# A change to a kernel

A Trainium2 kernel in raw Bass. Each change is traced through the code before it is run; then its result is given, and at the end why.

## The inputs

From the reference program:

~~~python
D_MODEL = 1024
BATCH = 1
SEQ = 256
DEPTH = 1
SSD_INNER = D_MODEL
SSD_HEAD_DIM = 64
SSD_HEADS = SSD_INNER // SSD_HEAD_DIM
SSD_GROUPS = 4
SSD_STATE = 128
SSD_CHUNK = 128
SSD_CONV = 4
SSD_BC = SSD_GROUPS * SSD_STATE
SSD_CONV_CH = SSD_INNER + 2 * SSD_BC
DT_MIN = 0.001
DT_MAX = 0.1
ATT_HEAD_DIM = 64
ATT_HEADS = D_MODEL // 128
ATT_INNER = ATT_HEADS * ATT_HEAD_DIM
Q_BLOCK = 128
N_GROUPS = 4
EXPERTS_PER_GROUP = 4
N_EXPERTS = N_GROUPS * EXPERTS_PER_GROUP
TOP_K = 2
EXPERT_FF = D_MODEL // 2
IN_SIZES = (SSD_INNER, SSD_CONV_CH, SSD_HEADS, ATT_INNER, ATT_INNER, ATT_INNER, ATT_HEADS, D_MODEL, D_MODEL)
N_IN = sum(IN_SIZES)
N_MOD = 6
DEEPNORM_ALPHA = (2 * DEPTH) ** 0.25
DEEPNORM_BETA = (8 * DEPTH) ** -0.25
LN_EPS = 1e-5
DEPTH_2 = 2
HEAD_DIM = 64
ROPE_THETA = 10000.0
NORM_EPS = 1e-6
QUERY_BLOCK = 128
N_MEM = 256
SWA_HEADS = 8
SWA_KV_HEADS = 2
SWA_WINDOW = 128
NSA_HEADS = 8
NSA_KV_GROUPS = 2
NSA_CMP_BLOCK = 32
NSA_CMP_STRIDE = 16
NSA_SEL_BLOCK = 64
def setup_inputs(seed=0):
    out = dict(first_inputs(seed))
    for name, value in second_inputs(seed + 1).items():
        if name != "x":
            out[name + "_2"] = value
    return out
def setup_inputs(seed=0):
    import zlib
    import numpy as np
    out = dict(_drawn_inputs(seed))
    spreads = {}
    factors = {'b_mod': 3.553,
     'conv_b': 5.441,
     'd_skip': 3.688,
     'ssd_norm_w': 4.55,
     'b_router_group': 6.046,
     'b_router_expert': 8.0,
     'swa_sinks_2': 3.651,
     'nsa_pe_k_2': 8.0,
     'mla_q_norm_2': 3.851,
     'norm_xattn_2': 3.464}
    for name, (base, spread) in spreads.items():
        noise = np.random.default_rng([zlib.crc32(name.encode()), seed]).standard_normal(out[name].shape)
        drawn = base * np.exp(spread * noise) if base else spread * noise
        out[name] = jnp.asarray(drawn.astype(out[name].dtype))
    for name, factor in factors.items():
        out[name] = (out[name] * factor).astype(out[name].dtype)
    return out
~~~

## The kernel

This version passes the check below. Parts that the changes do not touch are left out, as marked.

~~~python
from contextlib import ExitStack
import numpy as np
import concourse.bass as bass
from concourse import mybir
F32 = mybir.dt.float32
I32 = mybir.dt.int32
ALU = mybir.AluOpType
ACT = mybir.ActivationFunctionType
AX_X = mybir.AxisListType.X
P = 128
SEQ = 256
TB = SEQ // P
D = 1024
KD = D // P
HALF = 512
# ... lines 16 to 23 left out
OFF_Z, OFF_XBC, OFF_DT, OFF_Q, OFF_K, OFF_V, OFF_F, OFF_GS, OFF_GA = (
    int(v) for v in np.cumsum([0, D, CONV_TILES * P, SSD_HEADS, 512, 512, 512, FOX_HEADS, D]))
N_GROUPS, PER_GROUP = 4, 4
# ... lines 27 to 32 stand in the diff
CMP_BLOCK, CMP_STRIDE = 32, 16
N_CMP = (SEQ - CMP_BLOCK) // CMP_STRIDE + 1
CMP = N_CMP + 1
MLA_Q, MLA_KV, MLA_QK, MLA_ROPE = 384, 256, 96, 32
XH, XD = 4, 128
D_FF = 2816
KFF = D_FF // P
# ... lines 40 to 42 left out
IN_AT = [C_AQ, C_AK, C_BQ, C_KC, C_KW, (C_KW + C_G) // 2, C_G]
SLOTS = 3
SLOT = KD * HALF
# ... lines 46 to 54 stand in the diff
        uses = self.uses[self.part]
        assert name not in uses, name
        uses.append(name)
        return self.start[self.part] + rnd * self.per[self.part] + len(uses) - 1
    def end(self, rounds):
        n = len(self.uses[self.part])
        assert rounds == 1 or n == self.per[self.part], (self.part, n, self.per[self.part])
        self.total += rounds * n
    def nth(self, part, name, rnd=0):
        return self.start[part] + rnd * self.per[part] + self.uses[part].index(name) + 1
class Steps:
    def __init__(self, eng, sem):
        self.eng, self.sem, self.base, self.n, self.rnd, self.per = eng, sem, 0, 0, 0, 0
    def begin(self, rnd, per):
        self.n, self.rnd, self.per = 0, rnd, per
    def done(self, ins):
        ins.then_inc(self.sem, 1)
        self.n += 1
    def settle(self):
        self.eng.wait_ge(self.sem, self.base + self.rnd * self.per + self.n)
    def end(self, rounds=1):
        assert rounds == 1 or self.n == self.per, (self.n, self.per)
        self.base += rounds * self.n
        self.n, self.rnd, self.per = 0, 0, 0
class Named:
    def __init__(self, sem, **parts):
        self.sem, self.parts, self.start, total = sem, {}, {}, 0
        for part, (rounds, names) in parts.items():
            self.parts[part], self.start[part] = names, total
            total += rounds * len(names)
        self.total = total
    def at(self, part, name, rnd=0):
        names = self.parts[part]
        return self.start[part] + rnd * len(names) + names.index(name) + 1
# ... lines 89 to 95 stand in the diff
                + [f"gu{i}" for i in range(KFF // 2)] + [f"fd{i}" for i in range(6)])
FOX_STEPS = [("fox", pp, qb) for pp in range(2) for qb in range(TB)]
# ... lines 98 to 109 left out
ROUND = float(1.5 * 2 ** 23)
TURN = (6.28125, float(np.float32(2 * np.pi - 6.28125) // 2 ** -21 * 2 ** -21))
TURN = (*TURN, float(np.float32(2 * np.pi - TURN[0] - TURN[1])))
# ... lines 113 to 120 stand in the diff
        per = [0] * SLOTS
        for j, name in enumerate(names):
            per[(at + j) % SLOTS] += 16 * PIECES.get(name, 1) * (name != "unused")
        seen = [0] * SLOTS
        for j, name in enumerate(names):
            s = (at + j) % SLOTS
            seen[s] += 16 * PIECES.get(name, 1) * (name != "unused")
            place[part, name] = (s, landed[s] + seen[s], per[s])
        landed = [a + rounds * b for a, b in zip(landed, per)]
# ... lines 130 to 136 stand in the diff
    with ExitStack() as ctx, nc.allow_non_contiguous_dma(reason="small vectors turned onto partitions"):
        def sb(name, shape, dt=F32):
            return ctx.enter_context(nc.sbuf_tensor(name, shape, dt))
        def sem(name):
            return ctx.enter_context(nc.semaphore(name))
        ring = sb("ring", [P, SLOTS, SLOT])
        x_rows = sb("x_rows", [P, TB, D])
        h_rows = sb("h_rows", [P, TB, D])
        h_t = sb("h_t", [P, KD, SEQ])
        ident = sb("ident", [P, P])
        tri = sb("tri", [P, SEQ])
# ... lines 148 to 168 left out
        route_b = sb("route_b", [P, N_GROUPS + N_EXPERTS])
        rt = sb("rt", [P, TB, N_GROUPS + N_EXPERTS])
        rt_s = sb("rt_s", [P, 24, TB, PER_GROUP])
# ... lines 172 to 177 stand in the diff
        var_in = sb("var_in", [P, TB])
        rstd = sb("rstd", [P, TB])
# ... lines 180 to 193 left out
        def view(at, *shape):
            n = int(np.prod(shape))
            assert at + n <= ARENA, (at, shape)
            v = arena[:, at:at + n]
            if len(shape) == 2:
                v = v.rearrange("p (a b) -> p a b", b=shape[1])
            elif len(shape) == 3:
                v = v.rearrange("p (a b c) -> p a b c", b=shape[1], c=shape[2])
            return v
        at = 0
        mod = view(at, 6, D)
        xs = view(at, TB, SSD_HEADS, SSD_P)
        at += 6 * D
# ... lines 207 to 215 stand in the diff
        conv_tanh = view(at, CONV_TILES, SEQ)
        decay = view(at, TB * SSD_GROUPS, SSD_R, P)
# ... lines 218 to 221 left out
        resid = view(at, TB, D)
# ... lines 223 to 239 left out
        at = 0
# ... lines 241 to 278 left out
        at = S_AT + 3072
# ... lines 280 to 283 left out
        def bank(name, first, n):
            ap = ctx.enter_context(nc.psum_tensor(f"ps_{name}", [P, n * HALF], F32))
            return Bank(ap, sem(f"{name}_full"), sem(f"{name}_free"))
        G0, G1 = bank("g0", 0, 1), bank("g1", 1, 1)
# ... lines 288 to 293 stand in the diff
        consts = sem("consts")
        stored = sem("stored")
# ... lines 296 to 299 left out
        sums_exp, forget_ready = sem("sums_exp"), sem("forget_ready")
        seg_exp, seg_cut, decay_ready = sem("seg_exp"), sem("seg_cut"), sem("decay_ready")
# ... lines 302 to 307 stand in the diff
        squares = Named(sem("squares"), first=(1, ["gy"]), layer=(LAYERS, norms), last=(1, ["out"]))
        var_ready = Named(sem("var_ready"), first=(1, ["h", "gy", "ln1", "h2"]), mid=(1, ["ln2"]), layer=(LAYERS, norms), last=(1, ["out"]))
        rstd_ready = Named(sem("rstd_ready"), first=(1, ["h", "gy", "ln1", "h2"]), mid=(1, ["ln2"]), layer=(LAYERS, norms), last=(1, ["out"]))
# ... lines 311 to 313 left out
        masked = Named(sem("scores_masked"), first=(1, [step_tag(s) for s in FOX_STEPS]), layer=(LAYERS, [step_tag(s) for s in LAYER_STEPS]))
        probs = Named(sem("probs_ready"), first=(1, [step_tag(s) for s in FOX_STEPS]), layer=(LAYERS, [step_tag(s) for s in LAYER_STEPS]))
# ... lines 316 to 320 left out
        used = {}
        def chunk(eng, part, name, rnd=0):
            slot, count, per = PLACE[part, name]
            eng.wait_ge(landed[slot], count + rnd * per)
            return ring[:, slot, :]
        def keys(w, k, n):
            return w[:, 0:k * n].rearrange("p (k n) -> p k n", n=n)
        block = ctx.enter_context(nc.Block())
        @block.tensor
        def _(pe):
            def claim(b, name, rnd=0):
                v = b.turn(name, rnd)
# ... lines 333 to 339 stand in the diff
                for n, b in BANKS.items():
                    b.end(rounds)
            def turned(part, tag, n, rnd=0):
# ... lines 343 to 377 left out
            def score_step(part, step, q, kk, rnd=0):
                kind, pp, qb = step
# ... lines 380 to 382 left out
                for i in range(4):
                    half, pr = divmod(i, 2)
# ... lines 385 to 440 left out
            pe.wait_ge(rows.sem, rows.at("first", "h"))
# ... lines 442 to 467 left out
            for r in range(4):
                tb, half = divmod(r, 2)
# ... lines 470 to 496 left out
            for c in range(TB):
# ... lines 498 to 504 left out
                ins.then_inc(PT.full, 1)
# ... lines 506 to 510 left out
            pe.wait_ge(rows.sem, rows.at("first", "gy"))
# ... lines 512 to 515 left out
            pe.wait_ge(rows.sem, rows.at("first", "mg"))
            turn_rows("mg", [lambda tb, k=k: gate_att[:, tb, k * P:(k + 1) * P] for k in range(KD)])
            turned("first", "mg", 4)
            for name in ["o0", "o1"]:
                product_rows("first", name, name, h_t, keys(chunk(pe, "first", name), KD, HALF), KD, 0, HALF)
            pe.wait_ge(rows.sem, rows.at("first", "h2"))
            turn_rows("h2", [lambda tb, k=k: h_rows[:, tb, k * P:(k + 1) * P] for k in range(KD)])
# ... lines 523 to 559 stand in the diff
                pe.wait_ge(in_layer, 16 * 11 + l * (16 * 11))
                pe.transpose(X.ap[:, 0:G_END], stage[0:G_END, :], ident[0:G_END, 0:G_END]).then_inc(X.full, 1)
                pe.wait_ge(rows.sem, rows.at("layer", "mix", l))
# ... lines 563 to 570 left out
                pe.wait_ge(rows.sem, rows.at("layer", "lat", l))
# ... lines 572 to 582 left out
                pe.wait_ge(rows.sem, rows.at("layer", "twice", l))
                turn_rows("nsc", [pair(kc_twice, 0, i) for i in range(4)], l)
                pe.wait_ge(rows.sem, rows.at("layer", "swa", l))
# ... lines 586 to 589 left out
                pe.wait_ge(rows.sem, rows.at("layer", "nsa", l))
# ... lines 591 to 595 left out
                pe.wait_ge(rows.sem, rows.at("layer", "blk", l))
# ... lines 597 to 602 left out
                pe.wait_ge(rows.sem, rows.at("layer", "hcv", l))
# ... lines 604 to 621 left out
                    pe.wait_ge(probs.sem, probs.at("layer", tag, l))
# ... lines 623 to 633 left out
                pe.wait_ge(rows.sem, rows.at("layer", "mk", l))
# ... lines 635 to 640 left out
                        pe.wait_ge(rows.sem, rows.at("layer", "ob", l))
# ... lines 642 to 646 left out
                pe.wait_ge(rows.sem, rows.at("layer", "merged", l))
# ... lines 648 to 651 left out
                pe.wait_ge(rows.sem, rows.at("layer", "mem", l))
# ... lines 653 to 656 left out
                pe.wait_ge(rows.sem, rows.at("layer", "xattn", l))
# ... lines 658 to 667 left out
                pe.wait_ge(rows.sem, rows.at("layer", "ffn", l))
# ... lines 669 to 674 left out
                for c in range(6):
                    w = keys(chunk(pe, "layer", f"fd{c}", l), KF, D)
                    for k in range(4 * c, min(4 * c + 4, KFF)):
                        if k % 2 == 0:
                            pe.wait_ge(G1.free, G1.nth("layer", f"gu{k // 2}", l))
# ... lines 680 to 691 left out
        def _(sync):
            last = [None] * SLOTS
# ... lines 694 to 702 stand in the diff
                    if name == "dtf":
                        return [cols(t["w_in"][0], OFF_DT, SSD_HEADS), cols(t["w_in"][0], OFF_F, FOX_HEADS)]
# ... lines 705 to 728 left out
            def load(part, name, rnd=0):
                slot, before = PLACE[part, name][0], last[PLACE[part, name][0]]
                if before:
                    where, use = used[before[0], before[1]]
                    if isinstance(where, Bank):
                        sync.wait_ge(where.full, where.nth(before[0], use, before[2]))
                    else:
                        sync.wait_ge(where, use(before[2]))
                pieces = sources(part, name, rnd)
                if name == "cmp":
                    dst = ring[:, slot, 0:2 * 16 * HD].rearrange("p (v j n) -> p v j n", v=2, j=16)
                    dsts = [dst[:, 0], dst[:, 1]]
                elif part == "layer" and name in PAIRED:
                    dst = ring[:, slot, :].rearrange("p (k r f d) -> p k f r d", k=KD, f=2, d=HD)
                    src = pieces[0].rearrange("p k (f r d) -> p k f r d", f=2, d=HD)
                    dsts, pieces = ([v[:, k, f] for k in range(KD) for f in range(2)] for v in (dst, src))
                else:
                    n = sum(s.shape[2] for s in pieces)
                    dst = ring[:, slot, 0:pieces[0].shape[1] * n].rearrange("p (k n) -> p k n", n=n)
                    at_n = np.cumsum([0] + [s.shape[2] for s in pieces])
                    dsts = [dst[:, :, int(at_n[j]):int(at_n[j + 1])] for j in range(len(pieces))]
                for d, s in zip(dsts, pieces):
                    sync.dma_start(d, s).then_inc(landed[slot], 16)
# ... lines 752 to 765 stand in the diff
            sync.wait_ge(out_ready, 1)
            sync.dma_start(out[0].rearrange("(b p) n -> p b n", p=P), h_rows[:, :, :]).then_inc(stored, 16)
            sync.wait_ge(stored, 16)
        @block.gpsimd
        def _(pool):
# ... lines 771 to 799 left out
            pool.sem_inc(consts, 1)
# ... lines 801 to 817 left out
        def _(act):
# ... lines 819 to 872 left out
            for i in range(4):
                take("first", f"xbc{i}", lambda j, i=i: xbc_pad[:, 4 * i + 2 * j:4 * i + 2 * j + 2, CONV_K - 1:])
                if i == 0:
                    act.wait_ge(sp_abs, 1)
                    act.activation(a_log_b[:, :], a_log_b[:, :], ACT.Exp)
                    act.activation(sp[:, 1], sp[:, 1], ACT.Exp, scale=-1.0).then_inc(sp_exp, 1)
# ... lines 879 to 886 left out
            for i in range(2):
                for tb, b in enumerate(G):
                    act.wait_ge(b.full, b.nth("first", f"z{i}"))
                    act.activation(z_silu[:, tb, i * HALF:(i + 1) * HALF], b.ap[:, :], ACT.Tanh, scale=0.5).then_inc(z_tanhed, 1)
# ... lines 891 to 896 left out
            act.wait_ge(X.free, X.nth("first", "sums"))
# ... lines 898 to 900 left out
            act.activation(b_rows[:, :, :], O.ap[:, :].rearrange("p (g n) -> p g n", n=SSD_N), ACT.Copy).then_inc(O.free, 1)
# ... lines 902 to 905 left out
            act.activation(states[:, :, :], S.ap[:, :].rearrange("p (g n) -> p g n", n=SSD_R * SSD_P), ACT.Copy).then_inc(S.free, 1)
# ... lines 907 to 911 left out
            copy_turned("first", "h2", 4, lambda r: h_t[:, 2 * r:2 * r + 2, :])
            act.wait_ge(route_in, 1)
# ... lines 914 to 923 stand in the diff
                    act.dma_start(stage[lo:lo + n, :], t[name][l].rearrange("(t p) -> t p", p=P)).then_inc(in_layer, 16)
                for lo, name in ((G_PEK, "nsa_pe_k_2"), (G_PEV, "nsa_pe_v_2")):
# ... lines 926 to 929 left out
                act.wait_ge(x_ready.sem, x_ready.start["layer"] + l)
# ... lines 931 to 936 left out
                act.wait_ge(var_ready.sem, var_ready.at("layer", "qn", l))
                square_rows("layer", "kvn", lambda tb: proj[:, tb, C_KV:C_KR], lambda tb: lat[:, tb, MLA_Q:], l)
                act.activation(branch_g[:, :, :], proj[:, :, C_BG:C_QA], ACT.Tanh, scale=0.5).then_inc(bg_tanhed, 1)
# ... lines 940 to 956 left out
                act.wait_ge(X.full, X.nth("layer", "cmph", l))
                act.activation(cmp_h[:, 0:2].rearrange("p v g n -> p (v g n)"), X.ap[0:HD, 0:4 * CMP], ACT.Tanh, scale=0.5).then_inc(cmp_tanhed, 1)
                for qb in range(TB):
                    tag = f"cmp0{qb}"
                    n = masked.parts["layer"].index(tag)
                    act.wait_ge(masked.sem, masked.at("layer", tag, l))
                    act.activation(scores[:, n % 2, 0, 0:P], scores[:, n % 2, 0, 0:P], ACT.Exp, scale=-1.0).then_inc(cmp_exp, 1)
# ... lines 964 to 995 left out
        def _(dve):
            st = Steps(dve, dve_steps)
            def over(v, n):
                return v.unsqueeze(2).broadcast_to([v.shape[0], v.shape[1], n])
            def across(v, n):
                return v.unsqueeze(1).broadcast_to([v.shape[0], n, v.shape[1]])
# ... lines 1002 to 1032 left out
            def mask_step(part, step, rnd=0):
                kind, pp, qb = step
                tag, nk = step_tag(step), keys_of(step)
                n = masked.parts[part].index(tag)
                scale = {"mla": MLA_QK, "x": XD}.get(kind, HD) ** -0.5
                s4 = S.ap[:, :].rearrange("p (i n) -> p i n", n=SEQ)[:, :, 0:nk]
                dst = scores[:, n % 2, :, 0:nk]
# ... lines 1040 to 1058 left out
            def finish_step(part, step, dst, rnd=0, gate=None, width=HD):
                tag = step_tag(step)
                n = masked.parts[part].index(tag)
                total, inv = den[:, n % 2, 0:4], rden[:, n % 2, 0:4]
# ... lines 1063 to 1222 left out
            for r in range(4):
                tb, half = divmod(r, 2)
# ... lines 1225 to 1259 left out
            rms_rows("first", "gy", D, LN_EPS, lambda tb: ssd_y[:, tb, :], lambda tb: ssd_y[:, tb, :]).then_inc(rows.sem, 1)
            gain_turned("first", "gy", KD, y_turned, conv_col[:, nc_:])
            for i in range(2):
                for tb, b in enumerate(G):
                    cols = slice(i * HALF, (i + 1) * HALF)
# ... lines 1265 to 1275 left out
            for i in range(2):
                for tb, b in enumerate(G):
                    cols = slice(i * HALF, (i + 1) * HALF)
                    dve.wait_ge(b.full, b.nth("first", f"o{i}"))
                    dve.scalar_tensor_tensor(resid[:, tb, cols], b.ap[:, :], 0.5, mod[:, 2, cols], ALU.mult, ALU.mult).then_inc(b.free, 1)
# ... lines 1281 to 1287 left out
            scale_shift(h_rows[:, :, :], mod[:, 4, :], mod[:, 3, :]).then_inc(rows.sem, 1)
            for tb, b in enumerate(G):
                dve.wait_ge(b.full, b.nth("first", "route"))
                dve.tensor_tensor(rt[:, tb, :], b.ap[:, 0:N_GROUPS + N_EXPERTS], route_b[:, :], ALU.add).then_inc(b.free, 1)
            for b in G:
                dve.wait_ge(b.free, b.nth("first", "route"))
            def small(i):
                return rt_s[:, i]
            def one(i):
                return rt_s[:, i, :, 0]
            def do(ins):
                st.done(ins)
                st.settle()
# ... lines 1301 to 1307 left out
            dve.tensor_tensor(small(0), rt[:, :, 0:N_GROUPS], over(one(2), N_GROUPS), ALU.subtract).then_inc(route_in, 1)
# ... lines 1309 to 1312 left out
            for tb in range(TB):
                st.done(dve.tensor_reduce(rt_s[:, 9, tb, :], rt_m[:, tb, :].rearrange("p (g e) -> p e g", g=N_GROUPS), AX_X, ALU.add))
            st.settle()
            first_best(small(9), 10, 13)
# ... lines 1317 to 1322 stand in the diff
            do(dve.tensor_tensor(one(16), one(16), one(3), ALU.mult))
            do(dve.reciprocal(one(16), one(16)))
            do(dve.tensor_scalar(one(16), one(16), 0.5, None, ALU.mult))
            do(dve.tensor_tensor(one(17), one(16), rt_s[:, 12, :, 1], ALU.mult))
            do(dve.tensor_tensor(small(18), small(13), over(one(16), PER_GROUP), ALU.mult))
            do(dve.tensor_tensor(small(19), small(15), over(one(17), PER_GROUP), ALU.mult))
            do(dve.tensor_tensor(small(18), small(18), small(19), ALU.add))
# ... lines 1330 to 1353 stand in the diff
            with dve.Fori(0, LAYERS) as l:
                st.begin(l, LAYER_DVE_STEPS)
# ... lines 1356 to 1362 left out
                dve.wait_ge(X.full, X.nth("layer", "g_col", l))
                dve.tensor_copy(g_col[:, :], X.ap[:, 0:G_END]).then_inc(X.free, 1)
                rms_rows("layer", "mix", D, RMS_EPS, lambda tb: x_rows[:, tb, :], lambda tb: h_rows[:, tb, :], l).then_inc(rows.sem, 1)
                dve.wait_ge(X.free, X.nth("layer", "g_col", l))
# ... lines 1367 to 1392 left out
                dve.wait_ge(rows.sem, rows.at("layer", "swa", l))
# ... lines 1394 to 1401 left out
                rms_rows("layer", "kvn", MLA_KV, RMS_EPS, lambda tb: proj[:, tb, C_KV:C_KR], lambda tb: lat[:, tb, MLA_Q:], l).then_inc(rows.sem, 1)
# ... lines 1403 to 1407 left out
                dve.wait_ge(rows.sem, rows.at("layer", "nsa", l))
# ... lines 1409 to 1426 left out
                for v in range(2):
                    for half in range(2):
                        lanes = slice(HD * half, HD * half + HD)
# ... lines 1430 to 1474 left out
                for qb in range(TB):
                    dve.wait_ge(O.full, O.nth("layer", f"cmp0{qb}", l))
                    g0 = branch_g[:, qb, :].rearrange("p (h b) -> p h b", b=3)[:, :, 0]
                    dve.tensor_tensor(o_b[:, qb, :].rearrange("p (h d) -> p h d", d=HD), O.ap[:, :].rearrange("p (h d) -> p h d", d=HD),
                                      over(g0, HD), ALU.mult).then_inc(O.free, 1)
# ... lines 1480 to 1483 left out
                attention("layer", WIN_STEPS, crossed(o_b), l, branch(2), end=rows.sem)
                attention("layer", MLA_STEPS, lambda s: o_c[:, s[2], s[1] * SEQ:(s[1] + 1) * SEQ].rearrange("p (i d) -> p i d", d=HD), l)
                for j, name in enumerate("abc"):
                    for half in range(2):
                        for tb, b in enumerate(G):
                            m = merged[:, tb, half * HALF:(half + 1) * HALF]
                            g = gate_t[:, tb, j * D + half * HALF:j * D + (half + 1) * HALF]
                            dve.wait_ge(b.full, b.nth("layer", f"br{name}{half}", l))
                            dve.scalar_tensor_tensor(m if j == 0 else g, g, 1.0, b.ap[:, :], ALU.add, ALU.mult).then_inc(b.free, 1)
                            if j:
                                dve.wait_ge(b.free, b.nth("layer", f"br{name}{half}", l))
# ... lines 1495 to 1500 left out
                rms_rows("layer", "mem", D, RMS_EPS, lambda tb: mem_rows[:, tb, :], lambda tb: mem_rows[:, tb, :], l).then_inc(rows.sem, 1)
# ... lines 1502 to 1507 left out
                rms_rows("layer", "xattn", D, RMS_EPS, lambda tb: x_rows[:, tb, :], lambda tb: h_rows[:, tb, :], l).then_inc(rows.sem, 1)
                gain_turned("layer", "hx", KD, h_t, g_col[:, G_XATTN:], l)
                attention("layer", X_STEPS, lambda s: o_a[:, s[2], :].rearrange("p (i d) -> p i d", d=XD), l, None, XD)
                for half in range(2):
                    for tb, b in enumerate(G):
                        x = x_rows[:, tb, half * HALF:(half + 1) * HALF]
                        dve.wait_ge(b.full, b.nth("layer", f"xo{half}", l))
                        dve.tensor_tensor(x, b.ap[:, :], x, ALU.add).then_inc(b.free, 1)
# ... lines 1516 to 1522 stand in the diff
                    dve.tensor_tensor(ff_t[:, 2 * c:2 * c + 2, :].rearrange("p k n -> p (k n)"), ff_tmp[:, 2 + c % 2, :], G1.ap[:, :], ALU.mult)\
                        .then_inc(G1.free, 1)
# ... lines 1525 to 1530 left out
                dve.sem_inc(x_ready.sem, 1)
                st.settle()
            st.end(LAYERS)
            rms_rows("last", "out", D, RMS_EPS, lambda tb: x_rows[:, tb, :], lambda tb: h_rows[:, tb, :]).then_inc(last_rows, 1)
            dve.wait_ge(last_rows, 1)
            dve.wait_ge(in_ln, 16 * 5)
            dve.tensor_tensor(h_rows[:, :, :], h_rows[:, :, :], across(x_gain, TB), ALU.mult).then_inc(out_ready, 1)
# ... lines 1538 to 1561 left out
~~~

## The check

Each version is built for the chip and then run in the instruction-level simulator with its race detector on. The run must end, and the outputs must be finite and agree with the reference within bounds. A version can fail by a data race, a semaphore race, a deadlock, NaN or inf, wrong values, a read of memory that it has not written, or a refusal by the build. The simulator fills memory that was never written with NaN and refuses most reads of bytes that still belong to an earlier tile.

## Change 1, to the kernel above

~~~diff
--- before.py
+++ after.py
@@ -27,6 +27,10 @@
 N_EXPERTS = N_GROUPS * PER_GROUP
 FF = D // 2
 KF = FF // P
+SLOT_TOKENS = P // 2
+PAIRS = N_EXPERTS // 2
+ROUNDS = SEQ // SLOT_TOKENS
+PICKS = ROUNDS * N_EXPERTS + 2
 ALPHA = float(2.0 ** 0.25)
 LAYERS = 2
 HEADS, HD = 8, 64
@@ -46,9 +50,9 @@
 G_MIX, G_XATTN, G_MEM, G_FFN, G_QN, G_KVN, G_PEK, G_PEV, G_END = (
     int(v) for v in np.cumsum([0, KD, KD, KD, KD, MLA_Q // P, MLA_KV // P, 16, 16]))
 class Bank:
-    def __init__(self, ap, full, free):
+    def __init__(self, ap, full, free, given=0):
         self.ap, self.full, self.free = ap, full, free
-        self.start, self.per, self.uses, self.total = {}, {}, {}, 0
+        self.start, self.per, self.uses, self.total = {}, {}, {}, given
     def begin(self, part, per_round):
         self.part, self.start[part], self.per[part], self.uses[part] = part, self.total, per_round, []
     def turn(self, name, rnd=0):
@@ -89,7 +93,7 @@
 MOD_CHUNKS = [f"mod{i}" for i in range(6 * D // HALF)]
 FIRST_CHUNKS = (MOD_CHUNKS + ["dtf"] + [f"xbc{i}" for i in range(4)] + ["q", "k", "v", "z0", "z1", "ga0", "ga1",
                 "gs0", "gs1", "att", "so0", "so1", "o0", "o1"])
-EXPERT_CHUNKS = ["gate", "up", "down"]
+PAIR_CHUNKS = ["gate0", "up0", "gate1", "up1", "down0", "down1"]
 GATE_CHUNKS = [f"g{i}" for i in range(6)]
 LAYER_CHUNKS = ([f"in{i}" for i in range(6)] + ["g0", "qb", "kvb", "g1", "g2", "g3", "g4", "cmp", "g5"]
                 + ["bra", "brb", "brc", "out0", "out1", "memk", "memv", "xq", "xo"]
@@ -113,8 +117,8 @@
 PI_IN = 3.1415925
 ARENA = 31100
 PIECES = {"in0": 2 * KD, "in2": 2 * KD, "dtf": 2, "cmp": 2, **{f"gu{i}": 2 for i in range(KFF // 2)}}
-PARTS = {"first": (1, FIRST_CHUNKS), "moe": (N_EXPERTS, EXPERT_CHUNKS), "layer": (LAYERS, LAYER_CHUNKS + ["unused"])}
-assert len(PARTS["layer"][1]) % SLOTS == 0 and len(EXPERT_CHUNKS) % SLOTS == 0
+PARTS = {"first": (1, FIRST_CHUNKS), "layer": (LAYERS, LAYER_CHUNKS + ["unused"])}
+assert len(PARTS["layer"][1]) % SLOTS == 0 and len(PAIR_CHUNKS) == 2 * SLOTS
 def place_chunks():
     place, at, landed = {}, 0, [0] * SLOTS
     for part, (rounds, names) in PARTS.items():
@@ -130,7 +134,6 @@
         at += rounds * len(names)
     return place
 PLACE = place_chunks()
-MOE_USES = {"G0": 2, "G1": 2, "S": 1, "P": 1, "O": 0, "X": 0}
 LAYER_USES = {"G0": 40, "G1": 40, "S": 21, "P": 21, "O": 44, "X": 28}
 LAYER_DVE_STEPS = 132
 def two_blocks(nc, t, out):
@@ -172,6 +175,8 @@
         rt_m = sb("rt_m", [P, TB, N_EXPERTS])
         back = sb("back", [P, PER_GROUP])
         gates = sb("gates", [P, TB, N_EXPERTS])
+        rounds_f = sb("rounds_f", [P, 4])
+        rounds_i = sb("rounds_i", [1, 2], I32)
         bn = sb("bn", [P, TB, 2, 6])
         mean_var = sb("mean_var", [P, TB, 2])
         square_sum = sb("square_sum", [P, TB])
@@ -207,9 +212,18 @@
         b_mod = view(at, 1, 6 * D)
         conv = view(at, CONV_TILES, SEQ)
         ssd_y = view(at + CONV_TILES * SEQ, TB, D)
-        moe_acc = view(at, TB, D)
-        expert_t = view(at + 2 * D, 4, HALF)
-        hid_t = view(at + 4 * D, KF, SEQ)
+        pick = view(at, TB, P)
+        pick_g = view(at + SEQ, TB, P)
+        pick_t = view(at + 2 * SEQ, 1, SEQ)
+        taken_t = view(at + D, KD, P)
+        pair_y = view(at + 2 * D, 1, D)
+        expert_t = view(at + 3 * D, 4, KF * SLOT_TOKENS)
+        hid_t = view(at + 4 * D, 2, KF, SLOT_TOKENS)
+        place = view(at + 4 * D + 512, TB, PICKS)
+        gate_of = view(at + 4 * D + 768, TB, PICKS)
+        slot_row = view(at + 5 * D, 1, SLOT_TOKENS)
+        picked = view(at + 5 * D + 64, TB, N_EXPERTS)
+        load_of = view(at + 5 * D + 128, 1, N_EXPERTS)
         at += 6 * D
         PAD = SEQ + CONV_K - 1
         xbc_pad = view(at, CONV_TILES, PAD)
@@ -288,6 +302,9 @@
         S, PT = bank("s", 2, 2), bank("p", 4, 2)
         O, X = bank("o", 6, 1), bank("x", 7, 1)
         G, BANKS = (G0, G1), {"G0": G0, "G1": G1, "S": S, "P": PT, "O": O, "X": X}
+        M0, M1, MO, MX = (Bank(b.ap, sem(f"expert_{n}_full"), sem(f"expert_{n}_free"), given=1)
+                          for n, b in (("g0", G0), ("g1", G1), ("o", O), ("x", X)))
+        EXPERT_BANKS = (M0, M1, MO, MX)
         landed = [sem(f"landed{s}") for s in range(SLOTS)]
         in_x, in_small, in_ln, in_stage, in_route = (sem(n) for n in ("in_x", "in_small", "in_ln", "in_stage", "in_route"))
         in_c, in_vec = sem("in_c"), sem("in_vec")
@@ -302,6 +319,11 @@
         conv_ready, xdt_ready = sem("conv_ready"), sem("xdt_ready")
         route_in, route_out = sem("route_in"), sem("route_out")
         gate_tanhed, ff_used = sem("gate_tanhed"), sem("ff_used")
+        picked_ready, rounds_ready, sums_cleared = sem("picked_ready"), sem("rounds_ready"), sem("sums_cleared")
+        expert_landed = [sem(f"expert_landed{s}") for s in range(SLOTS)]
+        expert_used = sem("expert_used")
+        pick_ready, pick_g_ready = sem("pick_ready"), sem("pick_g_ready")
+        expert_tanhed, expert_steps = sem("expert_tanhed"), sem("expert_steps")
         z_tanhed = sem("z_tanhed")
         norms = ["mix", "qn", "kvn", "mem", "xattn", "ffn"]
         x_ready = Named(sem("x_ready"), mid=(1, ["x"]), layer=(LAYERS, ["ffn"]))
@@ -333,7 +355,7 @@
                 if not (isinstance(v, int) and v == 0):
                     pe.wait_ge(b.free, v)
             def begin(part):
-                per = MOE_USES if part == "moe" else LAYER_USES if part == "layer" else {}
+                per = LAYER_USES if part == "layer" else {}
                 for n, b in BANKS.items():
                     b.begin(part, per.get(n, 0))
             def end(rounds=1):
@@ -523,37 +545,95 @@
             turned("first", "h2", 4)
             pe.wait_ge(in_route, 32)
             product_rows("first", "route", "route", h_t, route_w, KD, 0, N_GROUPS + N_EXPERTS)
+            pe.wait_ge(picked_ready, 1)
+            claim(X, "places")
+            upto, ones = tri[:, 0:P], tri[:, P:SEQ]
+            pe.matmul(X.ap[:, 0:16], upto, picked[:, 0, :], start=True, stop=True)
+            pe.matmul(X.ap[:, 16:32], ones, picked[:, 0, :], start=True, stop=False)
+            pe.matmul(X.ap[:, 16:32], upto, picked[:, 1, :], start=False, stop=True)
+            pe.matmul(X.ap[:, 32:48], ones, picked[:, 0, :], start=True, stop=False)
+            pe.matmul(X.ap[:, 32:48], ones, picked[:, 1, :], start=False, stop=True)
+            pe.matmul(X.ap[:, 48:48 + SLOT_TOKENS], ones, tri[:, 0:SLOT_TOKENS], start=True, stop=True).then_inc(X.full, 1)
             end()
-            begin("moe")
-            with pe.Fori(0, N_EXPERTS) as e:
-                wg = keys(chunk(pe, "moe", "gate", e), KD, HALF)
-                wu = None
-                for f in range(2):
-                    for b, kind in ((G0, "gate"), (G1, "up")):
-                        claim(b, f"{kind}{f}", e)
-                        if kind == "up" and wu is None:
-                            wu = keys(chunk(pe, "moe", "up", e), KD, HALF)
-                        w = wg if kind == "gate" else wu
-                        for i in range(2):
+            def gather(q, name="taken"):
+                pe.wait_ge(pick_ready, q + 1)
+                for j, b in enumerate((MO, MX)):
+                    claim(b, name, q - 1)
+                    for i in range(4):
+                        k = 4 * j + i
+                        for tb in range(TB):
+                            ins = pe.matmul(b.ap[:, i * P:(i + 1) * P], h_rows[:, tb, k * P:(k + 1) * P], pick[:, tb, :],
+                                            start=tb == 0, stop=tb == TB - 1)
+                    ins.then_inc(b.full, 1)
+            def scatter(start=False, stop=False):
+                for tb, b in enumerate((S, PT)):
+                    for half in range(2):
+                        ins = pe.matmul(b.ap[:, half * HALF:(half + 1) * HALF], pick_t[:, 0, tb * P:(tb + 1) * P],
+                                        pair_y[:, 0, half * HALF:(half + 1) * HALF], start=start, stop=stop)
+                    if stop:
+                        ins.then_inc(b.full, 1)
+            begin("mid")
+            pe.wait_ge(sums_cleared, 1)
+            claim(S, "sums")
+            claim(PT, "sums")
+            scatter(start=True)
+            for b in EXPERT_BANKS:
+                b.begin("start", 0)
+            pe.wait_ge(rounds_ready, 1)
+            n_pairs = pe.value_load(rounds_i[0:1, 1:2], min_val=PAIRS, max_val=PAIRS * ROUNDS)
+            gather(0, "taken")
+            for b in EXPERT_BANKS:
+                b.end(1)
+            for b, n in ((M0, 2), (M1, 1), (MO, 2), (MX, 2)):
+                b.begin("moe", n)
+            for b in (MO, MX):
+                pe.wait_ge(b.free, b.nth("start", "taken"))
+            with pe.Fori(0, n_pairs) as q:
+                def weights(j):
+                    pe.wait_ge(expert_landed[j % SLOTS], q * 32 + 16 * (j // SLOTS + 1))
+                    return ring[:, j % SLOTS, :]
+                for b in (MO, MX):
+                    pe.wait_ge(b.free, q * 2 + 1)
+                for e, b in enumerate((M0, M1)):
+                    claim(b, f"hidden{e}", q)
+                    for kind in range(2):
+                        w = keys(weights(2 * e + kind), KD, HALF)
+                        for f in range(KF):
+                            at_f = (kind * KF + f) * SLOT_TOKENS
                             for k in range(KD):
-                                ins = pe.matmul(b.ap[:, i * SEQ:(i + 1) * SEQ], w[:, k, (2 * f + i) * P:(2 * f + i + 1) * P], h_t[:, k, :],
-                                                start=k == 0, stop=k == KD - 1)
-                        ins.then_inc(b.full, 1)
-                used["moe", "gate"], used["moe", "up"] = (G0, "gate1"), (G1, "up1")
-                wd = keys(chunk(pe, "moe", "down", e), KF, D)
-                claim(S, "down", e)
-                claim(PT, "down", e)
-                for k in range(KF):
-                    if k % 2 == 0:
-                        pe.wait_ge(G1.free, G1.nth("moe", f"up{k // 2}", e))
-                    for tb, b in enumerate((S, PT)):
-                        for half in range(2):
-                            ins = pe.matmul(b.ap[:, half * HALF:(half + 1) * HALF], hid_t[:, k, tb * P:(tb + 1) * P],
-                                            wd[:, k, half * HALF:(half + 1) * HALF], start=k == 0, stop=k == KF - 1)
-                        if k == KF - 1:
-                            ins.then_inc(b.full, 1)
-                used["moe", "down"] = (PT, "down")
-            end(N_EXPERTS)
+                                ins = pe.matmul(b.ap[:, at_f:at_f + SLOT_TOKENS], w[:, k, f * P:(f + 1) * P],
+                                                taken_t[:, k, e * SLOT_TOKENS:(e + 1) * SLOT_TOKENS], start=k == 0, stop=k == KD - 1)
+                        ins.then_inc(expert_used if kind == 0 else b.full, 1)
+                    if e == 0:
+                        for y in (MO, MX):
+                            pe.wait_ge(y.free, q * 2 + 2)
+                        pe.wait_ge(M0.free, q * 2 + 1)
+                        scatter()
+                claim(M0, "turned", q)
+                pe.wait_ge(pick_g_ready, q + 1)
+                for tb in range(TB):
+                    ins = pe.transpose(M0.ap[:, tb * P:(tb + 1) * P], pick_g[:, tb, :], ident[:, :])
+                ins.then_inc(M0.full, 1)
+                gather(q + 1)
+                for e, b in enumerate((M0, M1)):
+                    wd = keys(weights(4 + e), KF, D)
+                    pe.wait_ge(b.free, b.nth("moe", f"hidden{e}", q))
+                    lanes = slice(e * SLOT_TOKENS, (e + 1) * SLOT_TOKENS)
+                    for half, y in enumerate((MO, MX)):
+                        if e == 0:
+                            claim(y, "out", q)
+                        for k in range(KF):
+                            ins = pe.matmul(y.ap[lanes, :], hid_t[:, e, k, :], wd[:, k, half * HALF:(half + 1) * HALF],
+                                            start=k == 0, stop=k == KF - 1)
+                        if e == 1:
+                            ins.then_inc(y.full, 1)
+                    if e == 0:
+                        ins.then_inc(expert_used, 1)
+            for y in (MO, MX):
+                pe.wait_ge(y.free, n_pairs * 2 + 2)
+            pe.wait_ge(M0.free, n_pairs * 2 + 1)
+            scatter(stop=True)
+            end()
             begin("layer")
             with pe.Fori(0, LAYERS) as l:
                 claim(X, "g_col", l)
@@ -694,9 +774,6 @@
             def sources(part, name, rnd):
                 def cols(w, lo, n):
                     return w.rearrange("(k p) n -> p k n", p=P)[:, :, lo:lo + n]
-                if part == "moe":
-                    return [{"gate": lambda: cols(t["w_gate"][0, rnd], 0, FF), "up": lambda: cols(t["w_up"][0, rnd], 0, FF),
-                             "down": lambda: cols(t["w_down"][0, rnd], 0, D)}[name]()]
                 if part == "first":
                     if name.startswith("mod"):
                         return [t["w_mod"][0].rearrange("(p k) n -> p k n", p=P)[:, :, int(name[3:]) * HALF:(int(name[3:]) + 1) * HALF]]
@@ -752,14 +829,30 @@
                 last[slot] = (part, name, rnd)
             for name in FIRST_CHUNKS:
                 load("first", name)
-            for name in EXPERT_CHUNKS:
-                load("moe", name, 0)
-            with sync.Fori(1, N_EXPERTS) as e:
-                for name in EXPERT_CHUNKS:
-                    last[PLACE["moe", name][0]] = ("moe", name, e - 1)
-                    load("moe", name, e)
-            for name in EXPERT_CHUNKS:
-                last[PLACE["moe", name][0]] = ("moe", name, N_EXPERTS - 1)
+            for name, use, rnd in last:
+                where, what = used[name, use]
+                sync.wait_ge(where.full, where.nth(name, what, rnd))
+            done_with = {"gate0": (expert_used, lambda q: q * 3 + 2), "up0": (M0.full, lambda q: M0.nth("moe", "hidden0", q)),
+                         "gate1": (expert_used, lambda q: q * 3 + 3), "up1": (M1.full, lambda q: M1.nth("moe", "hidden1", q)),
+                         "down0": (expert_used, lambda q: q * 3 + 4), "down1": (MX.full, lambda q: MX.nth("moe", "out", q))}
+            def load_pair(p, q):
+                for j, name in enumerate(PAIR_CHUNKS):
+                    where, count = done_with[PAIR_CHUNKS[(j + SLOTS) % (2 * SLOTS)]]
+                    sync.wait_ge(where, count(q if j >= SLOTS else q - 1))
+                    w = t[f"w_{name[:-1]}"][0, p * 2 + int(name[-1])].rearrange("(k p) n -> p k n", p=P)
+                    dst = ring[:, j % SLOTS, :].rearrange("p (k n) -> p k n", n=w.shape[2])
+                    sync.dma_start(dst, w).then_inc(expert_landed[j % SLOTS], 16)
+            with sync.Fori(0, PAIRS) as p:
+                load_pair(p, p)
+            sync.wait_ge(rounds_ready, 1)
+            n_rounds = sync.value_load(rounds_i[0:1, 0:1], min_val=1, max_val=ROUNDS)
+            with sync.Fori(1, n_rounds) as again:
+                with sync.Fori(0, PAIRS) as p:
+                    load_pair(p, again * PAIRS + p)
+            for s in range(SLOTS):
+                where, count = done_with[PAIR_CHUNKS[SLOTS + s]]
+                used["moe", f"slot{s}"] = (where, lambda rnd, count=count: count(7))
+                last[s] = ("moe", f"slot{s}", 0)
             for rnd in range(LAYERS):
                 for name in LAYER_CHUNKS:
                     load("layer", name, rnd)
@@ -914,10 +1007,23 @@
             act.activation(rt_s[:, 1], rt_s[:, 0], ACT.Exp).then_inc(route_out, 1)
             act.wait_ge(route_in, 2)
             act.activation(rt_s[:, 12, :, 1:2], rt_s[:, 12, :, 0:1], ACT.Exp).then_inc(route_out, 1)
-            with act.Fori(0, N_EXPERTS) as e:
-                for f in range(2):
-                    act.wait_ge(G0.full, G0.nth("moe", f"gate{f}", e))
-                    act.activation(expert_t[:, f, :], G0.ap[:, :], ACT.Tanh, scale=0.5).then_inc(gate_tanhed, 1)
+            def take_tokens(at_q):
+                for j, b in enumerate((MO, MX)):
+                    act.wait_ge(b.full, at_q)
+                    act.activation(taken_t[:, 4 * j:4 * j + 4, :], b.ap[:, :].rearrange("p (k n) -> p k n", n=P), ACT.Copy).then_inc(b.free, 1)
+            act.wait_ge(rounds_ready, 1)
+            n_pairs = act.value_load(rounds_i[0:1, 1:2], min_val=PAIRS, max_val=PAIRS * ROUNDS)
+            take_tokens(MO.nth("start", "taken"))
+            with act.Fori(0, n_pairs) as q:
+                for e, b in enumerate((M0, M1)):
+                    act.wait_ge(b.full, b.nth("moe", f"hidden{e}", q))
+                    act.activation(expert_t[:, e, :], b.ap[:, 0:KF * SLOT_TOKENS], ACT.Tanh, scale=0.5).then_inc(expert_tanhed, 1)
+                act.wait_ge(M0.full, M0.nth("moe", "turned", q))
+                act.activation(pick_t[:, 0, :], M0.ap[:, 0:SEQ], ACT.Copy).then_inc(M0.free, 1)
+                take_tokens(MO.nth("moe", "taken", q))
+                for half, b in enumerate((MO, MX)):
+                    act.wait_ge(b.full, b.nth("moe", "out", q))
+                    act.activation(pair_y[:, 0, half * HALF:(half + 1) * HALF], b.ap[:, :], ACT.Copy).then_inc(b.free, 1)
             with act.Fori(0, LAYERS) as l:
                 for lo, name, n in ((G_MIX, "norm_mix_2", KD), (G_XATTN, "norm_xattn_2", KD), (G_MEM, "norm_mem_2", KD), (G_FFN, "norm_ffn_2", KD),
                                     (G_QN, "mla_q_norm_2", 3), (G_KVN, "mla_kv_norm_2", 2)):
@@ -1317,6 +1423,12 @@
             do(dve.scalar_tensor_tensor(small(14), small(13), -MASKED, small(9), ALU.mult, ALU.add))
             first_best(small(14), 11, 15)
             dve.tensor_tensor(one(12), one(11), one(10), ALU.subtract).then_inc(route_in, 1)
+            do(dve.tensor_tensor(small(20), small(13), small(15), ALU.add))
+            for tb in range(TB):
+                st.done(dve.tensor_tensor(picked[:, tb, :].rearrange("p (g e) -> p g e", g=N_GROUPS), over(rt_s[:, 8, tb, :], PER_GROUP),
+                                          across(rt_s[:, 20, tb, :], N_GROUPS), ALU.mult))
+            st.settle()
+            dve.sem_inc(picked_ready, 1)
             dve.wait_ge(route_out, 2)
             do(dve.tensor_reduce(one(3), small(1), AX_X, ALU.add))
             do(dve.tensor_scalar(one(16), rt_s[:, 12, :, 1], 1.0, None, ALU.add))
@@ -1330,24 +1442,67 @@
             for tb in range(TB):
                 st.done(dve.tensor_tensor(gates[:, tb, :].rearrange("p (g e) -> p g e", g=N_GROUPS), over(rt_s[:, 8, tb, :], PER_GROUP),
                                           across(rt_s[:, 18, tb, :], N_GROUPS), ALU.mult))
-            st.done(dve.memset(moe_acc[:, :, :], 0.0))
-            st.settle()
-            with dve.Fori(0, N_EXPERTS) as e:
-                for f in range(2):
-                    dve.wait_ge(gate_tanhed, 2 * e + f + 1)
-                    dve.scalar_tensor_tensor(expert_t[:, 2 + f, :], expert_t[:, f, :], 1.0, G0.ap[:, :], ALU.add, ALU.mult).then_inc(G0.free, 1)
-                    dve.wait_ge(G1.full, G1.nth("moe", f"up{f}", e))
-                    dve.wait_ge(G0.free, G0.nth("moe", f"gate{f}", e))
-                    dve.tensor_tensor(hid_t[:, 2 * f:2 * f + 2, :].rearrange("p k n -> p (k n)"), expert_t[:, 2 + f, :], G1.ap[:, :], ALU.mult)\
-                        .then_inc(G1.free, 1)
-                for tb, b in enumerate((S, PT)):
-                    dve.wait_ge(b.full, b.nth("moe", "down", e))
-                    dve.scalar_tensor_tensor(moe_acc[:, tb, :], b.ap[:, :], gates[:, tb, bass.ds(e, 1)], moe_acc[:, tb, :], ALU.mult, ALU.add)\
+            st.done(dve.memset(pick_t[:, 0, :], 0.0))
+            st.done(dve.memset(pair_y[:, 0, :], 0.0))
+            st.done(dve.memset(place[:, :, PICKS - 2:], 0.0))
+            st.done(dve.memset(gate_of[:, :, PICKS - 2:], 0.0))
+            st.settle()
+            for i in range(ROUNDS):
+                st.done(dve.tensor_copy(gate_of[:, :, i * N_EXPERTS:(i + 1) * N_EXPERTS], gates[:, :, :]))
+            st.settle()
+            dve.sem_inc(sums_cleared, 1)
+            dve.wait_ge(X.full, X.nth("first", "places"))
+            st.done(dve.tensor_copy(load_of[:, 0, :], X.ap[:, 32:48]))
+            st.done(dve.tensor_copy(slot_row[:, 0, :], X.ap[:, 48:48 + SLOT_TOKENS]))
+            do(dve.tensor_tensor(place[:, :, 0:N_EXPERTS], X.ap[:, 0:32].rearrange("p (t e) -> p t e", t=TB), picked[:, :, :], ALU.mult))
+            dve.sem_inc(X.free, 1)
+            for i in range(1, ROUNDS):
+                st.done(dve.tensor_scalar(place[:, :, i * N_EXPERTS:(i + 1) * N_EXPERTS], place[:, :, 0:N_EXPERTS],
+                                          -float(i * SLOT_TOKENS), None, ALU.add))
+            do(dve.tensor_reduce(rounds_f[:, 0:1], load_of[:, 0, :], AX_X, ALU.max))
+            do(dve.tensor_scalar(rounds_f[:, 1:2], rounds_f[:, 0:1], float(SLOT_TOKENS) + 0.5, 1.0, ALU.is_ge, ALU.add))
+            for i in range(2, ROUNDS):
+                do(dve.scalar_tensor_tensor(rounds_f[:, 1:2], rounds_f[:, 0:1], float(i * SLOT_TOKENS) + 0.5, rounds_f[:, 1:2], ALU.is_ge, ALU.add))
+            do(dve.tensor_scalar(rounds_f[:, 2:3], rounds_f[:, 1:2], float(PAIRS), None, ALU.mult))
+            do(dve.tensor_copy(rounds_i[:, :], rounds_f[0:1, 1:3]))
+            for b in EXPERT_BANKS:
+                dve.sem_inc(b.full, 1)
+                dve.sem_inc(b.free, 1)
+            dve.sem_inc(expert_used, 1)
+            dve.sem_inc(rounds_ready, 1)
+            def pick_slots(q, dst, gate):
+                for j in range(2):
+                    for tb in range(TB):
+                        c = bass.ds(q * 2 + j, 1)
+                        d = dst[:, tb, j * SLOT_TOKENS:(j + 1) * SLOT_TOKENS]
+                        if gate:
+                            ins = dve.tensor_scalar(d, slot_row[:, 0, :], place[:, tb, c], gate_of[:, tb, c], ALU.is_equal, ALU.mult)
+                        else:
+                            ins = dve.tensor_scalar(d, slot_row[:, 0, :], place[:, tb, c], None, ALU.is_equal)
+                return ins
+            n_pairs = dve.value_load(rounds_i[0:1, 1:2], min_val=PAIRS, max_val=PAIRS * ROUNDS)
+            pick_slots(0, pick, False).then_inc(pick_ready, 1)
+            pick_slots(0, pick_g, True).then_inc(pick_g_ready, 1)
+            dve.wait_ge(MX.full, MX.nth("start", "taken"))
+            es = Steps(dve, expert_steps)
+            with dve.Fori(0, n_pairs) as q:
+                es.begin(q, 2)
+                dve.wait_ge(MX.full, q * 2 + 1)
+                pick_slots(q + 1, pick, False).then_inc(pick_ready, 1)
+                for e, b in enumerate((M0, M1)):
+                    n = KF * SLOT_TOKENS
+                    dve.wait_ge(expert_tanhed, q * 2 + e + 1)
+                    es.done(dve.scalar_tensor_tensor(expert_t[:, 2 + e, :], expert_t[:, e, :], 1.0, b.ap[:, 0:n], ALU.add, ALU.mult))
+                    es.settle()
+                    dve.tensor_tensor(hid_t[:, e, :, :].rearrange("p k n -> p (k n)"), expert_t[:, 2 + e, :], b.ap[:, n:2 * n], ALU.mult)\
                         .then_inc(b.free, 1)
+                dve.wait_ge(M0.full, M0.nth("moe", "turned", q))
+                pick_slots(q + 1, pick_g, True).then_inc(pick_g_ready, 1)
+            for tb, b in enumerate((S, PT)):
+                dve.wait_ge(b.full, b.nth("mid", "sums"))
+                dve.tensor_tensor(resid[:, tb, :], b.ap[:, :], mod[:, 5, :], ALU.mult).then_inc(b.free, 1)
             for b in (S, PT):
-                dve.wait_ge(b.free, b.nth("moe", "down", N_EXPERTS - 1))
-            st.done(dve.tensor_tensor(resid[:, :, :], moe_acc[:, :, :], across(mod[:, 5, :], TB), ALU.mult))
-            st.settle()
+                dve.wait_ge(b.free, b.nth("mid", "sums"))
             residual_norm("mid", "ln2", ln_rows[:, 2, :], ln_rows[:, 3, :]).then_inc(x_ready.sem, 1)
             dve.wait_ge(x_ready.sem, 1)
             st.end()
@@ -1516,7 +1671,7 @@
                 rms_rows("layer", "ffn", D, RMS_EPS, lambda tb: x_rows[:, tb, :], lambda tb: h_rows[:, tb, :], l).then_inc(rows.sem, 1)
                 gain_turned("layer", "hf", KD, h_t, g_col[:, G_FFN:], l)
                 for c in range(KFF // 2):
-                    dve.wait_ge(gate_tanhed, 2 * N_EXPERTS + (KFF // 2) * l + c + 1)
+                    dve.wait_ge(gate_tanhed, l * (KFF // 2) + c + 1)
                     dve.scalar_tensor_tensor(ff_tmp[:, 2 + c % 2, :], ff_tmp[:, c % 2, :], 1.0, G0.ap[:, :], ALU.add, ALU.mult).then_inc(G0.free, 1)
                     dve.wait_ge(G1.full, G1.nth("layer", f"gu{c}", l))
                     dve.wait_ge(G0.free, G0.nth("layer", f"gu{c}", l))
~~~

### Trace

1. The diff, hunk by hunk.
 - Constants: SLOT_TOKENS 64, PAIRS 8, ROUNDS 4, PICKS 66.
 - `Bank` takes `given`, a starting count.
 - Six PAIR_CHUNKS replace the `moe` part of PLACE; MOE_USES goes.
 - New `rounds_f` and `rounds_i`; arena views `pick` to `load_of`.
 - M0, M1, MO, MX alias G0, G1, O, X with their own semaphores; new semaphores for the experts.
 - PE: `places` matmuls in X, `gather`, `scatter`, a loop of `n_pairs` trips, sums held in S and PT.
 - Sync: `load_pair`, one fixed loop and one nested loop of `n_rounds - 1` rounds, then `used["moe", "slot..."]`.
 - ACT: `take_tokens`, tanh, copies to `pick_t` and `pair_y`.
 - DVE: `picked`, places, rounds, pick masks, hidden products, final sums; the layer's `gate_tanhed` count is rebased.

2. Arena. Offsets in floats from the view's base: pick 0-256, pick_g 256-512, pick_t 512-768, taken_t 1024-2048, pair_y 2048-3072, expert_t 3072-4096, hid_t 4096-4608, place 4608-4740, gate_of 4864-4996, slot_row 5120-5184, picked 5184-5216, load_of 5248-5264. None overlap, and all end below 6*D = 6144. `rounds_f` and `rounds_i` add a few bytes.

3. Places. Is the rank right? If `tri[p, n]` is 1 for n >= p (its fill is left out), `upto` gives an inclusive rank and `ones` the total, so X 0:16 and 16:32 are ranks for both token blocks, 32:48 the loads, and 48:112 the row 1..64. Each accumulation group in X ends before the next `start=True`, so clearing the bank's bits hurts no open group. An unpicked place is 0, or -64i in round i, and never matches 1..64. The index for q+1 reaches at most 32*2+1 = 65, inside PICKS; columns 64 and 65 were cleared.

4. Rounds. Load L gives 1 + (L>=64.5) + (L>=128.5) + (L>=192.5). So `n_rounds` is 1 to 4 and `n_pairs` 8 to 32. Every `do` settles before `dve.sem_inc(rounds_ready, 1)`, so `rounds_i` has been written before the three other engines load it.

5. Bank counts. MX starts at 1 through DVE's increment; `taken` of `start` makes 2; in trip q `taken` is 2q+3 and `out` is 2q+4. PE enters trip q on free >= 2q+1. At q=0 the wait before the loop already demanded 2; at q=1 value 3 is the copy of `taken` from trip 0. The scatter waits for 2q+2: at q=1 that is 4, the `pair_y` copy of trip 0. M0: `hidden0` is 2q+2 and `turned` 2q+3; the scatter waits for 2q+1, the previous `turned`. All agree.

6. Masks. Can DVE overwrite `pick` early? In trip q it waits `MX.full >= q*2+1`; at q=1 that is 3, gather(1) complete. At q=0 the earlier wait for 2 covers gather(0). `pick_g` is rewritten after `M0.full` reaches `turned`. `pick_ready` is q+2 by gather(q+1). Closed.

7. PSUM. `scatter(start=True)` multiplies zeros into all four banks of S and PT; later calls accumulate. The Trainium skill's PSUM page says bits are cleared only over the bank and quadrants that a `first_mm` matmul writes, and no other group touches these four banks. The `out` groups use partitions 0-63, then 64-127, which are different quadrants, and e=0 is complete before e=1 starts. Hidden results fill 2*4*64 = 512 columns. ACT and DVE take turns on M0 through `expert_tanhed`.

8. Hidden work. `es.settle` separates the two DVE operations on expert_t[2+e]. hid_t[e] is rewritten only after the next hidden matmuls, which follow the old down matmuls on PE; matmuls complete in program order. Before the layer part PE waits for MO, MX and M0 free, and M1's free was waited before down1. Closed.

9. Ring during pairs. For q=0: slot 0 waits M1.full >= 1 (given), slot 1 expert_used >= 1 (given), slot 2 MX.full >= 2 (gather 0). Then up1 waits expert_used 3q+2, down0 M0.full 2q+2, down1 expert_used 3q+3. PE waits expert_landed at q*32+16 and q*32+32. One load per slot is in flight, so the shared count is not ambiguous. With q = again*8+p the same formulas hold in later rounds.

10. Ring after pairs. `used["moe", f"slot{s}"] = (where, lambda rnd, count=count: count(7))`. Does this cover the last trip? With `n_rounds` 1 the last trip is q=7: slot 0 needs M1.full >= 9, slot 1 expert_used >= 25, slot 2 MX.full >= 18. These are the last uses, so that case closes. With `n_rounds` 2 the last trip is q=15, whose down0 use is expert_used 49, not 25.

11. Following `n_rounds` 2. FIRST_CHUNKS has 12+1+4+3+4+2+1+2+2 = 31 names, so the first layer chunk `in0` takes slot 31 % 3 = 1. Sync has just issued down0 of trip 15 into slot 1 and down1 into slot 2. It then waits for expert_used >= 25, met long before, and issues `in0` into slot 1. PE reads down0 from slot 1 only after hidden1, the transposes and gather(16). Nothing orders `in0` with that read. It may not even follow the down0 DMA's landing, since no wait on `expert_landed[1]` covers it; the DMA page states that two DMAs are not ordered without the completion semaphore. `in1` in slot 2 likewise meets down1, and `in2` in slot 0 waits for 9 where up1 needs 17. That is a data race whenever a second round runs.

12. Does a second round run? It needs one expert with more than 64 of 256 tokens. The mean is 512/16 = 32. Routing takes one group and then two of its four experts, so a group with 100 tokens and an expert chosen by two thirds of them suffices. `b_router_group` is scaled by 6.046, `b_router_expert` by 8.0, and the shift `mod[:, 3]`, common to all tokens, is fed by `b_mod` scaled by 3.553; all skew the loads the same way for every token. The base draws are not printed, so this is likely rather than proven.

13. Remaining places. The first ring waits use `last` of the first part, three product chunks, before any pair load. The `gate_tanhed` count drops the 32 old expert increments together with their producers. S and PT are freed by DVE and waited before `residual_norm`. No wait is left without its increment.

14. Weighing. The only fault found is the fixed count of trip 7 guarding the ring after a number of trips set at run time. With a load above 64 it gives unordered accesses to the ring, reported before any value is compared. With every load at most 64 all counts close and the version would pass. The skewed router makes the former somewhat more likely, so the forecast is a data race on the ring.

Verdict before the run: it fails with a data race (chance of passing: 38 in 100).

### Result

The version deadlocked.

~~~text
DeadlockException: Deadlock detected!
simulate(): machine quiescent with 8 timeline(s) still parked — deadlock:
  The program has branches, so an instruction said to be still to come may never run.
  Core 0: SP is stuck at I-3614 (DMACopy, kernel.py:844): expert_used (Sem159) is 25 and must be >= 26. Everything found on this core that adds to it has run; DVE I-5362 (EventSemaphore, just before kernel.py:1483) is the last in program order.
  Core 0: PE is stuck at I-6517 (FusedRegOps, just before kernel.py:380): landed1 (Sem121) is 160 and must be >= 416. SP I-3630 (DMACopy, kernel.py:828) would add 16, but comes 9 instructions after I-3614, where SP is stuck; 65 more instructions would add to it.
  Core 0: PL is stuck at I-4000 (TensorTensor, kernel.py:896): var_ready (Sem167) is 6 and must be >= 7. DVE I-5519 (TensorScalarPtr, kernel.py:1116) adds 1 on each pass of its loop, and DVE is stuck in that loop at I-5549; 6 more instructions would add to it.
  Core 0: DVE is stuck at I-5549 (EventSemaphore, just before kernel.py:1529): g0_free (Sem101) is 31 and must be >= 33. ACT I-4292 (Activation, kernel.py:938) would add 1, but ACT is stuck at it; 39 more instructions would add to it.
  Core 0: ACT is stuck at I-4292 (Activation, kernel.py:938): g0_full (Sem100) is 31 and must be >= 32. PE I-1357 (Matmult, kernel.py:380) would add 1, but comes 8 instructions after I-6517, where PE is stuck; 39 more instructions would 
~~~

## Trying a fix

SP waits for `expert_used >= 26` in `load_pair`. Only `gate0`'s `q * 3 + 2` at q=8 gives 26, so SP is in the second round, loading `up1`. The value 25 is DVE's 1 plus 3 * 8 from PE: PE ran eight trips and left, so `n_pairs` is 8 and `n_rounds` is 1. Hence `sync.Fori(1, n_rounds)` ran its body for an empty range; the loop evidently tests after its body. PE's `landed1` 416 is 160 plus 256 from `in0`, queued behind. The ACT line is cut. A repair must give the round loop at least one trip. Counting all rounds from 0 does so, and loses no prefetch, since `gate0` already waits for DVE's `M1.full` increment. Steps 10 and 11 correctly describe `count(7)` as too early for two rounds; it needs the loaded count.

~~~diff
--- before.py
+++ after.py
@@ -843,14 +843,12 @@
                     dst = ring[:, j % SLOTS, :].rearrange("p (k n) -> p k n", n=w.shape[2])
                     sync.dma_start(dst, w).then_inc(expert_landed[j % SLOTS], 16)
-            with sync.Fori(0, PAIRS) as p:
-                load_pair(p, p)
             sync.wait_ge(rounds_ready, 1)
             n_rounds = sync.value_load(rounds_i[0:1, 0:1], min_val=1, max_val=ROUNDS)
-            with sync.Fori(1, n_rounds) as again:
+            with sync.Fori(0, n_rounds) as again:
                 with sync.Fori(0, PAIRS) as p:
                     load_pair(p, again * PAIRS + p)
             for s in range(SLOTS):
                 where, count = done_with[PAIR_CHUNKS[SLOTS + s]]
-                used["moe", f"slot{s}"] = (where, lambda rnd, count=count: count(7))
+                used["moe", f"slot{s}"] = (where, lambda rnd, count=count: count(n_rounds * PAIRS - 1))
                 last[s] = ("moe", f"slot{s}", 0)
             for rnd in range(LAYERS):
~~~

With `n_rounds` 1 SP now issues exactly eight pairs, then waits for M1.full 9, expert_used 25 and MX.full 18, all reached, so `in0` goes out. With more rounds the counts follow the last trip. The new wait on `rounds_ready` needs nothing from SP's pair loads. Risks are the run-time expressions in the ring waits, which PE's waits on `n_pairs` already resemble, and a fault in the layers that the deadlock hid. A pass is likelier than not. Chance of passing: 77 in 100.

The patched version passed the check.

The run confirms that SP no longer waits for a ninth trip; the patched version was not run on a chip. The patch cures the fault and keeps both loops' work. Waiting for `rounds_ready` before pair 0 gives up almost nothing. "A repair must give the round loop at least one trip" is false: a branch skipping an empty loop would do. The `count(n_rounds * PAIRS - 1)` hunk is still 7 here, so it is unproven.

## Why change 1 failed

With `n_rounds` loaded as 1, the range of `sync.Fori(1, n_rounds)` was empty, yet its body ran: a `Fori` with a bound loaded at run time runs its body once before the bound is tested. That rule comes from the message's arithmetic and the repair, not from a printed line or a skill page. Before the change SP's expert loop was `sync.Fori(1, N_EXPERTS)`, a fixed range that is never empty, and the other engines' loops had the matching fixed count.

A chip is likely harmed as well (not run): if it takes the branches simulated here, the wait has no increment left, and the Trainium skill's page on debugging hangs names unsatisfiable semaphore waits as a cause.

The trace in hindsight. Step 10 went wrong. It took `n_rounds` 1 and closed with "so that case closes", going straight to the waits after the loops. It assumed without checking that `sync.Fori(1, n_rounds)` makes no trip, although `min_val=1` permits the empty range. Step 1's "`n_rounds - 1` rounds" carries the same assumption. Step 9 extended its formulas to later rounds without asking whether PE makes a matching trip, and step 13's "No wait is left without its increment" is false for the wait in that extra pass.

Step 12 judged a second round likely; PE's eight trips show that no expert exceeded 64 tokens in this run. The arithmetic of steps 10 and 11 for two rounds holds. It is a real latent race on other inputs (not run), and the patched version does not have it, since its count follows `n_rounds`. Step 14 ranked it first although it needed a load that was never established. Its sentence "With every load at most 64 all counts close and the version would pass" is false: that was the case that ran, and the version deadlocked.

To carry over. When a change adds a loop whose bounds come from a value loaded at run time, try the smallest allowed bound: if the range can be empty, trace one pass of the body and check that each wait in it can still be met.
